# A change to a kernel

A Trainium2 kernel in Tile for eight cores. Each change is traced through the code before it is run; then its result is given, and at the end why.

## The inputs

From the reference program:

~~~python
D_MODEL = 1024
BATCH = 1
SEQ = 512
DEPTH = 1
HEAD_DIM = 64
HEADS_PER_GROUP = D_MODEL // 2 // HEAD_DIM
ATTN_PATTERN = ((128, 1), (512, 4), (2048, 16))
N_ATTN_GROUPS = len(ATTN_PATTERN)
ATTN_WIDTH = HEADS_PER_GROUP * HEAD_DIM
QKV_GROUP_WIDTH = N_ATTN_GROUPS * ATTN_WIDTH
BLK = 128
SSM_WIDTH = D_MODEL // 2
SSM_GROUP = 16
SSM_GROUPS = SSM_WIDTH // SSM_GROUP
SSM_STATE = 64
DT_MIN = 1e-3
DT_MAX = 1e-1
D_FF = ((8 * D_MODEL + 3 * 256 - 1) // (3 * 256)) * 256
EPS = 1e-6
IN_COLS = 3 * QKV_GROUP_WIDTH + SSM_WIDTH + 2 * D_MODEL
SPLIT_POINTS = (QKV_GROUP_WIDTH, 2 * QKV_GROUP_WIDTH, 3 * QKV_GROUP_WIDTH,
                3 * QKV_GROUP_WIDTH + SSM_WIDTH, 3 * QKV_GROUP_WIDTH + SSM_WIDTH + D_MODEL)
kernel_name = "hybrid_gated_dilated_attn_s5_swiglu"
~~~

The reference program's inputs, by name, type and shape, before any split over the cores:

~~~text
x: bfloat16 [1, 512, 1024]
g_mix: bfloat16 [1, 1024]
w_in: bfloat16 [1, 1024, 7168]
g_q: bfloat16 [1, 64]
g_k: bfloat16 [1, 64]
w_attn_proj: bfloat16 [1, 512, 1024]
lambda_re: bfloat16 [1, 32, 64]
lambda_im: bfloat16 [1, 32, 64]
log_dt: bfloat16 [1, 32]
b_re: bfloat16 [1, 32, 64, 16]
b_im: bfloat16 [1, 32, 64, 16]
c_re: bfloat16 [1, 32, 16, 64]
c_im: bfloat16 [1, 32, 16, 64]
d_skip: bfloat16 [1, 512]
w_glu_a: bfloat16 [1, 512, 1024]
w_glu_b: bfloat16 [1, 512, 1024]
w_out: bfloat16 [1, 1024, 1024]
g_ffn: bfloat16 [1, 1024]
w_ffn_gate: bfloat16 [1, 1024, 2816]
w_ffn_up: bfloat16 [1, 1024, 2816]
w_ffn_down: bfloat16 [1, 2816, 1024]
~~~

## The kernel

This version passes the check below.

~~~python
import math
from concourse import mybir
import concourse.bass as bass
BF = mybir.dt.bfloat16
F32 = mybir.dt.float32
FR = mybir.dt.float32r
I32 = mybir.dt.int32
ALU = mybir.AluOpType
ACT = mybir.ActivationFunctionType
AX = mybir.AxisListType
GR = [list(range(8))]
EPS = 1e-6
NEG = -1.0e30
MAGIC = 12582912.0
TWO_PI = 6.283185
def input_shard_spec():
    c8 = ("core_a", "core_b", "hbm")
    return {
        "lambda_re": (None, c8, None),
        "lambda_im": (None, c8, None),
        "log_dt": (None, c8),
        "b_re": (None, c8, None, None),
        "b_im": (None, c8, None, None),
        "c_re": (None, c8, None, None),
        "c_im": (None, c8, None, None),
        "d_skip": (None, c8),
        "w_ffn_gate": (None, None, c8),
        "w_ffn_up": (None, None, c8),
        "w_ffn_down": (None, c8, None),
    }
def kernel(tc, ins, outs):
    nc = tc.nc
    V, S, G, T, SP = nc.vector, nc.scalar, nc.gpsimd, nc.tensor, nc.sync
    pid = SP.partition_id()
    with (
        tc.sbuf_pool(name="sb", bufs=1) as sb,
        tc.sbuf_pool(name="wk", bufs=2) as wk,
        tc.psum_pool(name="ps", bufs=1) as psp,
        tc.manual_schedule(engines={mybir.EngineType.Activation, mybir.EngineType.PE, mybir.EngineType.DVE, mybir.EngineType.Pool}),
    ):
        def ps(bank, dt=F32, shape=None, name="ps"):
            return psp.tile(shape or [128, 512], dt, name=name, tag=f"b{bank}")
        def mm(out, lhsT, rhs, start, stop):
            T.matmul(out, lhsT=lhsT, rhs=rhs, start=start, stop=stop, skip_group_check=True)
        x = ins["x"][0]
        w_in = ins["w_in"][0]
        S.preload_act_table_set("natural_log_exp_and_others")
        ones = sb.tile([128, 128], BF, name="ones")
        V.memset(ones[:], 1.0)
        wup = ps(7, name="wup")
        for i in range(22):
            mm(wup[:, 0:128], ones[:], ones[:], True, True)
        def sm(name, shape=(128, 4), dt=F32, **kw):
            return sb.tile(list(shape), dt, name=name, **kw)
        def tt(out, a, b, op, e=V):
            e.tensor_tensor(out=out, in0=a, in1=b, op=op)
        def ts(out, a, s1, s2, o0, o1=None, e=V):
            if o1 is None:
                e.tensor_scalar(out=out, in0=a, scalar1=s1, scalar2=None, op0=o0)
            else:
                e.tensor_scalar(out=out, in0=a, scalar1=s1, scalar2=s2, op0=o0, op1=o1)
        xt = sb.tile([128, 4, 1024], BF, name="xt")
        rowA = sb.tile([8, 128], BF, name="rowA")
        rowB = sb.tile([8, 2, 64], BF, name="rowB")
        rowC = sb.tile([12, 2, 64], BF, name="rowC")
        for i in range(4):
            (SP if i % 2 == 0 else S).dma_start(out=xt[:, i, :], in_=x[i * 128:(i + 1) * 128, :])
        ident = sb.tile([128, 128], BF, name="ident")
        G.affine_select(out=ident[:], in_=ones[:], pattern=[[-1, 128]], compare_op=ALU.is_equal, fill=0.0, base=0, channel_multiplier=1)
        ldt = sb.tile([128, 4], BF, name="ldt")
        b1 = sb.tile([128, 4, 16], BF, name="b1")
        b2 = sb.tile([128, 4, 16], BF, name="b2")
        c1 = sb.tile([64, 128], BF, name="c1")
        c2 = sb.tile([64, 128], BF, name="c2")
        with nc.allow_non_contiguous_dma(reason="small parameter vectors"):
            G.dma_start(out=rowA[:], in_=ins["g_mix"][0].rearrange("(a p) -> a p", p=128))
            G.dma_start(out=rowB[0:4], in_=ins["lambda_re"][0].unsqueeze(1).to_broadcast([4, 2, 64]))
            G.dma_start(out=rowB[4:8], in_=ins["lambda_im"][0].unsqueeze(1).to_broadcast([4, 2, 64]))
            G.dma_start(out=ldt[:], in_=ins["log_dt"][0:1, :].to_broadcast([128, 4]))
            G.dma_start(out=rowC[2:3], in_=ins["g_q"][0:1, :].unsqueeze(1).to_broadcast([1, 2, 64]))
            G.dma_start(out=rowC[3:4], in_=ins["g_k"][0:1, :].unsqueeze(1).to_broadcast([1, 2, 64]))
            G.dma_start(out=b1[0:64], in_=ins["b_re"][0].rearrange("g p c -> p g c"))
            G.dma_start(out=b1[64:128], in_=ins["b_im"][0].rearrange("g p c -> p g c"))
            G.dma_start(out=c1[:, 0:64], in_=ins["c_re"][0].rearrange("g c p -> (g c) p"))
            G.dma_start(out=c1[:, 64:128], in_=ins["c_im"][0].rearrange("g c p -> (g c) p"))
            G.dma_start(out=rowC[0:2].rearrange("j a b -> j (a b)").rearrange("j (t q) -> j t q", t=4),
                        in_=ins["d_skip"][0].rearrange("(j q) -> j q", j=2).unsqueeze(1).to_broadcast([2, 4, 32]))
            G.dma_start(out=rowC[4:12], in_=ins["g_ffn"][0].rearrange("(a p) -> a p", p=128).rearrange("a (u v) -> a u v", u=2))
        wraw = sb.tile([128, 8, 10, 64], BF, name="wraw")
        wsrc = w_in[:, 0:5120].rearrange("(a p) (b e c) -> p a b e c", p=128, b=10, e=8)
        for k in range(8):
            SP.dma_start(out=wraw[:, k], in_=wsrc[:, k, :, bass.ds(pid, 1), :].rearrange("p b e c -> p b (e c)"))
        wG = sb.tile([128, 2, 8, 128], BF, name="wG")
        p128 = SP.snap(pid * 128)
        for j in range(2):
            SP.dma_start(out=wG[:, j], in_=w_in[:, bass.ds(p128 + 5120 + 1024 * j, 128)].rearrange("(a p) c -> p a c", p=128))
        xo = sb.tile([64, 1024], BF, name="xo")
        SP.dma_start(out=xo[:], in_=x[bass.ds(pid * 64, 64), :])
        wGb = sb.tile([128, 4, 1024], BF, name="wGb")
        wGl = sb.tile([128, 4, 1024], BF, name="wGl")
        wAt = sb.tile([128, 4, 1024], BF, name="wAt")
        SP.dma_start(out=wAt[:], in_=ins["w_attn_proj"][0].rearrange("(r p) c -> p r c", p=128))
        SP.dma_start(out=wGb[:], in_=ins["w_glu_b"][0].rearrange("(r p) c -> p r c", p=128))
        SP.dma_start(out=wGl[:], in_=ins["w_glu_a"][0].rearrange("(r p) c -> p r c", p=128))
        wO = sb.tile([128, 8, 1024], BF, name="wO")
        SP.dma_start(out=wO[:], in_=ins["w_out"][0].rearrange("(a p) c -> p a c", p=128))
        wFg = sb.tile([128, 8, 352], BF, name="wFg")
        wFu = sb.tile([128, 8, 352], BF, name="wFu")
        SP.dma_start(out=wFg[:], in_=ins["w_ffn_gate"][0].rearrange("(a p) c -> p a c", p=128))
        SP.dma_start(out=wFu[:], in_=ins["w_ffn_up"][0].rearrange("(a p) c -> p a c", p=128))
        wFd = sb.tile([128, 3, 1024], BF, name="wFd")
        SP.dma_start(out=wFd[:, 0:2, :], in_=ins["w_ffn_down"][0, 0:256, :].rearrange("(a p) c -> p a c", p=128))
        SP.dma_start(out=wFd[0:96, 2, :], in_=ins["w_ffn_down"][0, 256:352, :])
        oblk = sb.tile([128, 128], BF, name="oblk")
        V.memset(oblk[:], 0.0)
        V.memset(oblk[0:64, 0:64], 1.0)
        V.memset(oblk[64:128, 64:128], 1.0)
        epst = sb.tile([128, 3], F32, name="epst")
        V.memset(epst[:, 0:1], EPS)
        V.memset(epst[:, 1:2], EPS * EPS)
        V.memset(epst[:, 2:3], math.pi / 2)
        zer = sb.tile([128, 256], BF, name="zer")
        V.memset(zer[:], 0.0)
        vv0 = sb.tile([128, 4, 128], BF, name="vv0")
        vv = sb.tile([128, 4, 2, 128], BF, name="vv")
        V.memset(vv0[:, :, 64:128], 1.0)
        V.memset(vv[:, :, :, 64:128], 1.0)
        Wp = sb.tile([128, 2, 7, 32], BF, name="Wp")
        V.memset(Wp[:], 0.0)
        Wz = sb.tile([128, 2, 4, 4, 32], BF, name="Wz")
        V.memset(Wz[:], 0.0)
        pw = sm("pw", (128, 5, 2, 4))
        V.memset(pw[:, 0, 0], 1.0)
        V.memset(pw[:, 0, 1], 0.0)
        identf = sb.tile([128, 128], F32, name="identf")
        identr = sb.tile([128, 128], FR, name="identr")
        V.tensor_copy(identf[:], ident[:])
        V.tensor_copy(identr[:], identf[:])
        kio = sm("kio", (128, 128))
        G.iota(kio[:], [[1, 128]], base=0, channel_multiplier=0, allow_small_or_imprecise_dtypes=True)
        gi = sm("gi", (128, 1), I32)
        G.iota(gi[:], [[0, 1]], base=0, channel_multiplier=1)
        di = sb.tile([128, 128], I32, name="di")
        G.iota(di[:], [[1, 128]], base=128, channel_multiplier=-1)
        one1 = sb.tile([1, 1], F32, name="one1")
        V.memset(one1[:], 1.0)
        xR = sb.tile([128, 8, 512], FR, name="xR")
        xB = sb.tile([128, 8, 512], BF, name="xB")
        ss = sm("ss")
        junk = sb.tile([128, 1024], BF, name="junk")
        dt_ = sm("dt_")
        def sqr(i):
            S.activation(out=junk[:], in_=xt[:, i, :], func=ACT.Square, accum_out=ss[:, i:i + 1])
        sqr(0)
        for i in range(4):
            pt = ps(i, BF, [128, 8, 128], name="pt")
            for k in range(8):
                T.transpose(pt[:, k, :], xt[:, i, k * 128:(k + 1) * 128], ident[:])
            if i % 2 == 0:
                V.tensor_copy(xR[:, :, i * 128:(i + 1) * 128], pt[:])
            else:
                S.copy(xR[:, :, i * 128:(i + 1) * 128], pt[:])
                if i == 1:
                    sqr(1)
            G.tensor_copy(xB[:, :, i * 128:(i + 1) * 128], xR[:, :, i * 128:(i + 1) * 128].bitcast(F32))
        S.activation(out=dt_[:], in_=ldt[:], func=ACT.Exp)
        S.preload_act_table_set("silu_and_others")
        sqr(2)
        sqr(3)
        V.tensor_scalar(out=di[:], in0=di[:], scalar1=3, scalar2=None, op0=ALU.bitwise_and)
        ts(gi[:], gi[:], 4, 1, ALU.arith_shift_right, ALU.bitwise_and)
        for i in range(8):
            mm(wup[:], ones[:], xt[:, i % 4, 0:512], True, True)
        pp = ps(4, BF, [128, 8], name="pp")
        T.transpose(pp[:], rowA[:], ident[0:8, 0:8])
        pp2 = ps(5, BF, [128, 8], name="pp2")
        T.transpose(pp2[:], rowB[:].rearrange("r a b -> r (a b)"), ident[0:8, 0:8])
        gmix = sb.tile([128, 8], F32, name="gmix")
        V.tensor_copy(gmix[:], pp[:])
        mT0 = sb.tile([128, 256], BF, name="mT0")
        G.affine_select(out=mT0[:], in_=zer[:, 0:256], pattern=[[1, 256]], compare_op=ALU.is_ge, fill=NEG, base=0, channel_multiplier=-1)
        G.affine_select(out=mT0[:], in_=mT0[:], pattern=[[-1, 256]], compare_op=ALU.is_ge, fill=NEG, base=128, channel_multiplier=1)
        mN0 = mT0
        mS1 = sb.tile([128, 128], BF, name="mS1")
        G.affine_select(out=mS1[:], in_=zer[:, 0:128], pattern=[[-1, 128]], compare_op=ALU.is_ge, fill=NEG, base=0, channel_multiplier=1)
        mT1 = sb.tile([128, 128], BF, name="mT1")
        G.affine_select(out=mT1[:], in_=zer[:, 0:128], pattern=[[1, 128]], compare_op=ALU.is_ge, fill=NEG, base=0, channel_multiplier=-1)
        m4 = sb.tile([128, 128], F32, name="m4")
        mS2 = sb.tile([128, 128], BF, name="mS2")
        mT2 = sb.tile([128, 128], BF, name="mT2")
        mg, nmg = sm("mg", (128, 3)), sm("nmg", (128, 2))
        G.tensor_copy(m4[:], di[:])
        ts(m4[:], m4[:], 0.0, NEG, ALU.is_gt, ALU.mult, G)
        tt(mS2[:], m4[:], mS1[:], ALU.add, G)
        tt(mT2[:], m4[:], mT1[:], ALU.add, G)
        G.tensor_copy(mg[:, 1:2], gi[:])
        ts(mg[:, 0:1], mg[:, 1:2], -1.0, 1.0, ALU.mult, ALU.add, G)
        ts(nmg[:], mg[:, 0:2], -1.0, None, ALU.mult, None, G)
        def frac(out, a, tmp, e=V):
            ts(tmp, a, MAGIC, MAGIC, ALU.add, ALU.subtract, e)
            tt(out, a, tmp, ALU.subtract, e)
        prb_ = sb.tile([128, 8], F32, name="prb_")
        prc_ = sb.tile([128, 12], F32, name="prc_")
        lr, li = prb_[:, 0:4], prb_[:, 4:8]
        dsk, gq, gffn = prc_[:, 0:2], prc_[:, 2:4], prc_[:, 4:12]
        gC = sm("gC", (128, 1))
        Lr, th, tmp, phi = sm("Lr"), sm("th"), sm("tmp"), sm("phi")
        ang, tmp3 = sm("ang", (128, 4, 4)), sm("tmp3", (128, 4, 4))
        ph4 = ang[:, 3]
        trg, th2 = sm("trg", (128, 3, 4)), sm("th2")
        rt = sm("rt", (128, 4, 128))
        rt2 = sm("rt2", (128, 4, 128))
        rt3 = sm("rt3", (128, 4, 128))
        def prelim(i):
            if i == 0:
                V.tensor_copy(prb_[:], pp2[:])
                tt(Lr[:], lr, dt_[:], ALU.mult)
                tt(th[:], li, dt_[:], ALU.mult)
                ts(phi[:], th[:], 1.0 / (2 * math.pi), None, ALU.mult)
            elif i == 1:
                frac(phi[:], phi[:], tmp[:])
                ts(ang[:, 0], phi[:], 0.5, None, ALU.mult)
                V.tensor_copy(ang[:, 1], phi[:])
            elif i == 2:
                ts(ang[:, 2], phi[:], 0.25, None, ALU.add)
                ts(ang[:, 3], phi[:], 4.0, None, ALU.mult)
                frac(ang[:], ang[:], tmp3[:])
                S.activation(out=th2[:], in_=Lr[:], func=ACT.Tanh, scale=0.5)
                S.activation(out=trg[:], in_=ang[:, 0:3], func=ACT.Sin, scale=TWO_PI)
                S.preload_act_table_set("natural_log_exp_and_others")
                tt(rt[:], kio[:].unsqueeze(1).to_broadcast([128, 4, 128]), ph4.unsqueeze(2).to_broadcast([128, 4, 128]), ALU.mult, G)
                frac(rt2[:], rt[:], rt3[:], G)
        sh, sn, cs = trg[:, 0], trg[:, 1], trg[:, 2]
        em1, mag, nr, den, ta = sm("em1"), sm("mag"), sm("nr"), sm("den"), sm("ta")
        ni = pw[:, 1, 1]
        cc = sm("cc", (128, 2, 4))
        tp2 = sm("tp2", (128, 2, 4))
        tp3 = sm("tp3", (128, 2, 4))
        q4 = sm("q4", (128, 4, 2, 4))
        tq = sm("tq", (128, 4, 4))
        cr_b = cc[:, 0:1, :].to_broadcast([128, 4, 4])
        ci_b = cc[:, 1:2, :].to_broadcast([128, 4, 4])
        rho = sm("rho")
        def powers(n):
            a, b = pw[:, n - 1], pw[:, 1]
            tt(tp2[:], a, b[:, 0:1].to_broadcast([128, 2, 4]), ALU.mult)
            tt(tp3[:], a, b[:, 1:2].to_broadcast([128, 2, 4]), ALU.mult)
            tt(pw[:, n, 0], tp2[:, 0], tp3[:, 1], ALU.subtract)
            tt(pw[:, n, 1], tp2[:, 1], tp3[:, 0], ALU.add)
        steps = [
            lambda: (tt(den[:], lr, lr, ALU.mult), tt(ta[:], li, li, ALU.mult)),
            lambda: (tt(den[:], den[:], ta[:], ALU.add), V.reciprocal(den[:], den[:])),
            lambda: (ts(tmp[:], th2[:], -1.0, 1.0, ALU.mult, ALU.add), V.reciprocal(tmp[:], tmp[:])),
            lambda: (V.scalar_tensor_tensor(out=em1[:], in0=th2[:], scalar=2.0, in1=tmp[:], op0=ALU.mult, op1=ALU.mult), ts(mag[:], em1[:], 1.0, None, ALU.add)),
            lambda: (tt(pw[:, 1, 0], mag[:], cs, ALU.mult), tt(pw[:, 1, 1], mag[:], sn, ALU.mult)),
            lambda: (tt(nr[:], em1[:], cs, ALU.mult), tt(tmp[:], sh, sh, ALU.mult)),
            lambda: (V.scalar_tensor_tensor(out=nr[:], in0=tmp[:], scalar=-2.0, in1=nr[:], op0=ALU.mult, op1=ALU.add), tt(cc[:, 1], ni, lr, ALU.mult)),
            lambda: (tt(cc[:, 0], nr[:], lr, ALU.mult), tt(ta[:], ni, li, ALU.mult)),
            lambda: (tt(cc[:, 0], cc[:, 0], ta[:], ALU.add), tt(ta[:], nr[:], li, ALU.mult)),
            lambda: (tt(cc[:, 1], cc[:, 1], ta[:], ALU.subtract), tt(cc[:], cc[:], den[:].unsqueeze(1).to_broadcast([128, 2, 4]), ALU.mult)),
            lambda: powers(2),
            lambda: powers(3),
            lambda: (tt(q4[:, :, 0], pw[:, 0:4, 0], cr_b, ALU.mult), tt(tq[:], pw[:, 0:4, 1], ci_b, ALU.mult)),
            lambda: (tt(q4[:, :, 0], q4[:, :, 0], tq[:], ALU.subtract), tt(q4[:, :, 1], pw[:, 0:4, 1], cr_b, ALU.mult)),
            lambda: (tt(tq[:], pw[:, 0:4, 0], ci_b, ALU.mult), tt(q4[:, :, 1], q4[:, :, 1], tq[:], ALU.add)),
            lambda: (ts(b2[0:64], b1[64:128], -1.0, None, ALU.mult), V.tensor_copy(b2[64:128], b1[0:64])),
            lambda: powers(4),
            lambda: (tt(rho[:], mag[:], mag[:], ALU.mult), tt(rho[:], rho[:], rho[:], ALU.mult)),
        ]
        def run(n):
            for _ in range(n):
                if steps:
                    steps.pop(0)()
        rsn = sm("rsn")
        rsr = sm("rsr", dt=FR)
        sse = sm("sse", dt=BF)
        rB = sm("rB", (128, 512))
        rs4 = sm("rs4")
        wR = sb.tile([128, 8, 6, 64], FR, name="wR")
        pz = [ps((6, 7, 0)[j], name=f"pz{j}") for j in range(3)]
        pvu, pv1, prb = ps(1, name="pvu"), ps(2, name="pv1"), ps(4, name="prb")
        pu, pv0 = pvu[:, 0:256], pvu[:, 256:512]
        def wqk(k):
            wv = wraw[:, k, 0:6, :].rearrange("p (h b) c -> p h b c", h=2)
            ts(wR[:, k, 0:4].rearrange("p (h b) c -> p h b c", h=2), wv[:, :, 0:2], gmix[:, k:k + 1], None, ALU.mult)
            ts(wR[:, k, 4:6], wv[:, :, 2], gmix[:, k:k + 1], None, ALU.mult)
        def mqk(k):
            for j in range(3):
                mm(pz[j][:], wR[:, k, 2 * j:2 * j + 2, :], xR[:, k, :], k == 0, k == 7)
        def wvu(k):
            S.activation(out=wraw[:, k, 6:10, :], in_=wraw[:, k, 6:10, :], func=ACT.Identity, scale=gmix[:, k:k + 1])
        def mvu(k):
            for j in range(2):
                for t in range(4):
                    mm(pu[32 * t:32 * t + 32, j * 128:(j + 1) * 128], wraw[:, k, 9, 32 * j:32 * j + 32], xB[:, k, t::4], k == 0 and j == 0, k == 7)
            for b in range(4):
                mm(pv0[:, b * 64:(b + 1) * 64], xB[:, k, b * 128:(b + 1) * 128], wraw[:, k, 6, :], False, k == 7)
            for r in range(4):
                mm(pv1[:, r * 128:(r + 1) * 128], xB[:, k, r::4], wraw[:, k, 7:9, :], k == 0 and r == 0, k == 7)
        for k in range(8):
            wqk(k)
            mqk(k)
            if k < 4:
                wvu(k)
            if 2 <= k <= 4:
                prelim(k - 2)
            if k >= 5:
                run(2)
        S.activation(out=rsn[:], in_=ss[:], func=ACT.Ln, bias=epst[:, 0:1], scale=1.0 / 1024)
        S.activation(out=rsr[:], in_=rsn[:], func=ACT.Exp, scale=-0.5)
        S.activation(out=rsn[:], in_=rsn[:], func=ACT.Exp, scale=-0.5)
        ts(sse[:], ss[:], 64.0 * EPS / 1024, None, ALU.mult)
        wvu(4)
        wvu(5)
        ppc = ps(5, BF, [128, 12], name="ppc")
        T.transpose(ppc[:], rowC[:].rearrange("r a b -> r (a b)"), ident[0:12, 0:12])
        V.tensor_copy(prc_[:], ppc[:])
        V.tensor_copy(gC[0:64], gq[0:64, 0:1])
        V.tensor_copy(gC[64:128], gq[64:128, 1:2])
        for w in (1, 0):
            tt(wG[:, w], wG[:, w], gmix.unsqueeze(2).to_broadcast([128, 8, 128]), ALU.mult, G)
        sq = [sb.tile([128, 512], BF, name=f"sq{j}") for j in range(3)]
        rq = [sb.tile([128, 512], F32, name=f"rq{j}") for j in range(3)]
        pss = [None] * 3
        def n_sq(j):
            S.activation(out=sq[j][:], in_=pz[j][:], func=ACT.Square)
        def n_pss(j):
            pss[j] = ps((5, 3, 5)[j], name="pss")
            mm(pss[j][:], oblk[:], sq[j][:], True, False)
            for i in range(4):
                mm(pss[j][:, i * 128:(i + 1) * 128], sse[:, i:i + 1].to_broadcast([128, 128]), ident[:], False, i == 3)
        def n_ln(j):
            S.activation(out=rq[j][:], in_=pss[j][:], func=ACT.Ln, bias=epst[:, 1:2], scale=1.0 / 64)
        def n_ex(j):
            S.activation(out=rq[j][:], in_=rq[j][:], func=ACT.Exp, scale=-0.5)
        pgs = [None, None]
        def gates(j):
            pgs[j] = ps((3, 7)[j], name="pg")
            for k in range(8):
                mm(pgs[j][:], wG[:, 1 - j, k, :], xB[:, k, :], k == 0, k == 7)
        gz = sb.tile([128, 2, 512], F32, name="gz")
        n_sq(0)
        n_sq(1)
        n_pss(0)
        n_ln(0)
        mvu(0)
        n_sq(2)
        n_pss(1)
        n_ln(1)
        n_ex(0)
        n_ex(1)
        for i in range(4):
            mm(prb[:, i * 128:(i + 1) * 128], rsr[:, i:i + 1].to_broadcast([128, 128]), identr[:], True, True)
        V.tensor_copy(rB[:], prb[:])
        mvu(1)
        n_pss(2)
        n_ln(2)
        n_ex(2)
        wvu(6)
        wvu(7)
        S.preload_act_table_set("silu_and_others")
        mvu(2)
        mvu(3)
        mvu(4)
        run(20)
        ssmt = sb.tile([128, 4, 5, 4, 16], F32, name="ssmt", tag="xt")
        va, vb, w1, w2 = (ssmt[:, i] for i in range(4))
        bc5 = lambda t, n: t.unsqueeze(1).to_broadcast([128, n, 4, 16])
        Vj = sb.tile([128, 2, 4, 32], BF, name="Vj")
        tt(va[:, 0:4], bc5(b1[:], 4), q4[:, :, 0, :].unsqueeze(3).to_broadcast([128, 4, 4, 16]), ALU.mult, G)
        tt(vb[:, 0:4], bc5(b2[:], 4), q4[:, :, 1, :].unsqueeze(3).to_broadcast([128, 4, 4, 16]), ALU.mult, G)
        for n in range(4):
            tt(Vj[:, :, 3 - n, :], va[:, n].rearrange("p (j g) c -> p j (g c)", j=2), vb[:, n].rearrange("p (j g) c -> p j (g c)", j=2), ALU.add, G)
        ts(c1[:, 64:128], c1[:, 64:128], -1.0, None, ALU.mult, None, G)
        G.tensor_copy(c2[:, 0:64], c1[:, 64:128])
        ts(c2[:, 64:128], c1[:, 0:64], -1.0, None, ALU.mult, None, G)
        qk = []
        for j in range(2):
            t = sb.tile([128, 512], FR, name=f"qk{j}")
            V.scalar_tensor_tensor(out=t[:], in0=pz[j][:], scalar=gq[:, j:j + 1], in1=rq[j][:], op0=ALU.mult, op1=ALU.mult)
            qk.append(t)
        q2 = sb.tile([64, 512], FR, name="q2")
        k2 = sb.tile([64, 512], FR, name="k2")
        qT = [qk[0][0:64], qk[0][64:128], q2[:]]
        kT = [qk[1][0:64], qk[1][64:128], k2[:]]
        mx0 = sm("mx0", dt=BF)
        mx = sm("mx", (128, 2, 4))
        p0s = []
        for hb in range(2):
            p0 = ps(6 + hb, name="p0")
            for b in (2 * hb, 2 * hb + 1):
                c0, k0 = (128, 0) if b == 0 else (0, (b - 1) * 128)
                o = p0[:, (b % 2) * 256 + c0:(b % 2) * 256 + 256]
                mm(o, qT[0][:, b * 128:(b + 1) * 128], kT[0][:, k0:(b + 1) * 128], b % 2 == 0, False)
                mm(o, ident[:], mN0[:, c0:256], False, b % 2 == 1)
            p0s.append(p0)
        p1s = [ps(5, name="p1")]
        for r in range(4):
            mm(p1s[0][:, r * 128:(r + 1) * 128], qT[1][:, r::4], kT[1][:, r::4], r == 0, False)
        mm(p1s[0][:].rearrange("p (r k) -> p r k", r=4), ident[:], mS1[:].unsqueeze(1).to_broadcast([128, 4, 128]), False, True)
        pr4 = ps(3, name="pr4")
        for r in range(4):
            mm(pr4[:, r:r + 1], rB[0:1, r::4], one1[:], True, True)
        mvu(5)
        V.tensor_reduce(out=mx0[:, 0:1], in_=p0s[0][:, 128:256], axis=AX.X, op=ALU.max)
        V.tensor_reduce(out=mx0[:, 1:2], in_=p0s[0][:, 256:512], axis=AX.X, op=ALU.max)
        V.scalar_tensor_tensor(out=q2[:], in0=pz[2][0:64], scalar=gC[0:64], in1=rq[2][0:64], op0=ALU.mult, op1=ALU.mult)
        V.scalar_tensor_tensor(out=k2[:], in0=pz[2][64:128], scalar=gC[64:128], in1=rq[2][64:128], op0=ALU.mult, op1=ALU.mult)
        V.tensor_copy(rs4[:], pr4[:, 0:4])
        p1s.append(ps(4, name="p1"))
        for r in range(4):
            mm(p1s[1][:, r * 128:(r + 1) * 128], qT[2][:, r::4], kT[2][:, r::4], r == 0, False)
        mm(p1s[1][:].rearrange("p (r k) -> p r k", r=4), ident[:], mS2[:].unsqueeze(1).to_broadcast([128, 4, 128]), False, True)
        V.tensor_reduce(out=mx0[:, 2:4], in_=p0s[1][:].rearrange("p (b k) -> p b k", b=2), axis=AX.X, op=ALU.max)
        for g in (1, 2):
            V.tensor_reduce(out=mx[:, g - 1, :], in_=p1s[g - 1][:].rearrange("p (r k) -> p r k", r=4), axis=AX.X, op=ALU.max)
        pts = []
        def scores_t(g):
            if g == 0:
                for hb in range(2):
                    p0 = ps((0, 6)[hb], name="pt0")
                    first = True
                    for kb in (2 * hb, 2 * hb + 1):
                        n = 256 if kb < 3 else 128
                        o = p0[:, (kb - 2 * hb) * 256:(kb - 2 * hb) * 256 + n]
                        mm(o, kT[0][:, kb * 128:(kb + 1) * 128], qT[0][:, kb * 128:kb * 128 + n], first, False)
                        first = False
                        mm(o, ident[:], mT0[:, 0:n], False, False)
                    pts.append(p0)
            else:
                p1 = ps((None, 7, 5)[g], name="pt1")
                for r in range(4):
                    mm(p1[:, r * 128:(r + 1) * 128], kT[g][:, r::4], qT[g][:, r::4], r == 0, False)
                mm(p1[:].rearrange("p (r k) -> p r k", r=4), ident[:], (mT1, mT2)[g - 1][:].unsqueeze(1).to_broadcast([128, 4, 128]), False, False)
                pts.append(p1)
        mx2 = sm("mx2")
        nM = sb.tile([128, 4], BF, name="nM")
        tt(mx2[:], mx[:, 0], mx[:, 1], ALU.max)
        pm = ps(7, name="pm")
        for b in range(4):
            for r in range(4):
                mm(pm[32 * b:32 * b + 32, r:r + 1], ident[:, r::4], mx0[:, b:b + 1], True, True)
        tt(mx2[:], pm[:, 0:4], mx2[:], ALU.max)
        ts(nM[:], mx2[:], -1.0, None, ALU.mult)
        ptr = ps(3, BF, [128, 3, 128], name="ptr")
        pe_ = ptr[:, 2].rearrange("p (a c) -> p a c", a=2)
        T.transpose(pe_[:, 0], c1[:], ident[0:64, 0:64])
        T.transpose(pe_[:, 1], c2[:], ident[0:64, 0:64])
        pv = ptr[:, 0:2]
        for j in range(2):
            T.transpose(pv[:, j], Vj[:, j].rearrange("p t q -> p (t q)"), ident[:])
        E = sm("E", (128, 2, 4, 16))
        V.tensor_copy(E[:].rearrange("p a g c -> p a (g c)"), pe_)
        are = pw[:, :, 0, :].unsqueeze(3).to_broadcast([128, 5, 4, 16])
        aim = pw[:, :, 1, :].unsqueeze(3).to_broadcast([128, 5, 4, 16])
        tt(w1, bc5(E[:, 0], 5), are, ALU.mult, G)
        tt(va, bc5(E[:, 1], 5), aim, ALU.mult, G)
        tt(w1, w1, va, ALU.add, G)
        tt(w2, bc5(E[:, 1], 5), are, ALU.mult, G)
        tt(vb, bc5(E[:, 0], 5), aim, ALU.mult, G)
        tt(w2, w2, vb, ALU.subtract, G)
        for j in range(2):
            G.tensor_copy(Wp[:, j, 3:7, :], w1[:, 0:4, 2 * j:2 * j + 2, :].rearrange("p n g c -> p n (g c)"))
        for wi, w_ in enumerate((w1, w2)):
            for g2 in range(2):
                G.tensor_copy(Wz[:, wi, g2::2, :, 16 * g2:16 * g2 + 16], w_[:, 1:5, g2::2, :].rearrange("p n j c -> p j n c"))
        scores_t(0)
        mvu(6)
        mvu(7)
        scores_t(1)
        scores_t(2)
        tt(vv0[:, :, 0:64], pv0[:, 0:256].rearrange("p (b e) -> p b e", b=4), rsn[:].unsqueeze(2).to_broadcast([128, 4, 64]), ALU.mult)
        tt(vv[:, :, :, 0:64], pv1[:].rearrange("p (r g e) -> p r g e", r=4, g=2),
           rs4[:].unsqueeze(2).unsqueeze(3).to_broadcast([128, 4, 2, 64]), ALU.mult)
        U = sb.tile([128, 2, 128], BF, name="U")
        for t in range(4):
            q = slice(32 * t, 32 * t + 32)
            tt(U[q], pu[q, 0:256].rearrange("p (j k) -> p j k", j=2), rB[q, t::4].unsqueeze(1).to_broadcast([32, 2, 128]), ALU.mult)
        WS = sb.tile([128, 4, 2, 128], BF, name="WS")
        for j in range(2):
            for g2 in range(2):
                g = 2 * j + g2
                ts(WS[:, g, 0, :], pv[:, j], mg[:, g2:g2 + 1], None, ALU.mult)
                ts(WS[:, g, 1, 0:64], pv[:, j, 64:128], mg[:, g2:g2 + 1], None, ALU.mult)
                ts(WS[:, g, 1, 64:128], pv[:, j, 0:64], nmg[:, g2:g2 + 1], None, ALU.mult)
        d0 = sm("d0", (128, 4, 128), tag="rq2")
        V.tensor_copy(d0[:], rho[:].unsqueeze(2).to_broadcast([128, 4, 128]))
        V.memset(d0[:, :, 0:1], 0.0)
        rsin = sb.tile([128, 4, 128], BF, name="rsin")
        rcos = sb.tile([128, 4, 128], BF, name="rcos")
        S.activation(out=rt[:], in_=rt2[:], func=ACT.Abs)
        S.activation(out=rsin[:], in_=rt2[:], func=ACT.Sin, scale=TWO_PI)
        S.activation(out=rcos[:], in_=rt[:], func=ACT.Sin, scale=-TWO_PI, bias=epst[:, 2:3])
        S.preload_act_table_set("natural_log_exp_and_others")
        aA = sb.tile([64, 512], BF, name="aA")
        aS = sb.tile([128, 512], BF, name="aS")
        P0 = sb.tile([128, 4, 256], BF, name="P0")
        P1s = []
        for hb in range(2):
            for kb in (2 * hb, 2 * hb + 1):
                n = 256 if kb < 3 else 128
                o = pts[hb][:, (kb - 2 * hb) * 256:(kb - 2 * hb) * 256 + n]
                for r in range(4):
                    mm(o[:, r::4], nM[:, r:r + 1].to_broadcast([128, 128]), ident[:, 32 * kb:32 * kb + n // 4], False, True)
            n = 512 if hb == 0 else 384
            S.activation(out=P0[:, 2 * hb:2 * hb + 2, :].rearrange("p a q -> p (a q)")[:, 0:n], in_=pts[hb][:, 0:n], func=ACT.Exp, scale=0.125)
        for g in (1, 2):
            for r in range(4):
                mm(pts[1 + g][:, r * 128:(r + 1) * 128], nM[:, r:r + 1].to_broadcast([128, 128]), ident[:], False, True)
            P1 = wk.tile([128, 4, 128], BF, name="P1")
            S.activation(out=P1[:].rearrange("p r q -> p (r q)"), in_=pts[1 + g][:], func=ACT.Exp, scale=0.125)
            P1s.append(P1)
        po = ps(4, name="po")
        for kb in range(4):
            n = 256 if kb < 3 else 128
            mm(po[:, kb * 128:kb * 128 + n], vv0[:, kb, :], P0[:, kb, 0:n], kb == 0, False)
        for g in (1, 2):
            for r in range(4):
                mm(po[:, r::4], vv[:, r, g - 1, :], P1s[g - 1][:, r, :], False, g == 2 and r == 3)
        rden = sb.tile([64, 512], F32, name="rden", tag="rq0")
        S.activation(out=rden[:], in_=po[64:128, :], func=ACT.Ln)
        S.activation(out=rden[:], in_=rden[:], func=ACT.Exp, scale=-1.0)
        S.preload_act_table_set("gelu_apprx_tanh_and_others")
        s1 = ps(0, name="s1")
        s2 = ps(6, name="s2")
        for g in range(4):
            mm(s1[:, g * 128:(g + 1) * 128], WS[:, g, 0, :], U[:, g // 2, :], True, True)
            mm(s2[:, g * 128:(g + 1) * 128], WS[:, g, 1, :], U[:, g // 2, :], True, True)
        z1 = sb.tile([128, 512], BF, name="z1")
        z2 = sb.tile([128, 512], BF, name="z2")
        z3 = sb.tile([128, 512], BF, name="z3")
        fl = lambda t: t[:].rearrange("p g k -> p (g k)")
        gates(0)
        pzz = ps(2, name="pzz")
        for j in range(2):
            for t in range(4):
                mm(pzz[32 * t:32 * t + 32, 128 * j:128 * j + 128], Vj[:, j, 3, :], Wp[:, j, 3 - t:7 - t, :].rearrange("p n q -> p (n q)"), True, True)
        gates(1)
        tt(z1[:], s1[:], fl(rcos), ALU.mult)
        tt(z2[:], s2[:], fl(rsin), ALU.mult)
        tt(z1[:], z1[:], z2[:], ALU.add)
        V.tensor_tensor(out=aA[:], in0=po[0:64, :], in1=rden[:], op=ALU.mult)
        RA = sb.tile([64, 8, 64], BF, name="RA")
        with tc.collective(replica_groups=GR, shared_outs=[RA[:]], sems=1, stream="a") as c:
            n = c.remote_dma_broadcast_einops(RA[:], aA[:], remote_sem=c.sems[0], rearrange="R p (S f) -> S p R f", sizes=dict(S=8))
            c.wait_inc(c.sems[0], n, acquire=[RA[:]])
        V.tensor_tensor_scan(z3[:], fl(d0), z1[:], 0.0, ALU.mult, ALU.add)
        Tz = sb.tile([128, 2, 4, 32], BF, name="Tz")
        tzf = sm("tzf", (128, 2, 4, 32))
        V.tensor_tensor(out=tzf[:].rearrange("p j t (g c) -> p (j t) g c", g=2), in0=pzz[:, 0:256].rearrange("p (t g c) -> p t g c", t=8, g=2),
                        in1=mg[:, 0:2].unsqueeze(1).unsqueeze(3).to_broadcast([128, 8, 2, 16]), op=ALU.mult)
        Pc = sb.tile([128, 4, 128], BF, name="Pc")
        Psn = sb.tile([128, 4, 128], BF, name="Psn")
        tt(fl(Pc), z3[:], fl(rcos), ALU.mult)
        tt(fl(Psn), z3[:], fl(rsin), ALU.mult)
        for j in range(2):
            V.scalar_tensor_tensor(out=Tz[:, j].rearrange("p t q -> p (t q)"), in0=ident[:], scalar=dsk[:, j:j + 1],
                                   in1=tzf[:, j].rearrange("p t q -> p (t q)"), op0=ALU.mult, op1=ALU.add)
        tg = sb.tile([128, 2, 512], BF, name="tg", tag="rq1")
        for j in range(2):
            tt(gz[:, j], pgs[j][:], rB[:], ALU.mult)
        py = ps(5, name="py")
        for t in range(4):
            for i, (g2, w_, p_) in enumerate(((0, 0, Pc), (1, 0, Pc), (0, 1, Psn), (1, 1, Psn))):
                if i == 0:
                    for j in range(2):
                        o = py[64 + 32 * j:96 + 32 * j, :].rearrange("p (k t) -> p t k", t=4)
                        mm(o[:, t, :], Tz[:, j, t, :], U[:, j, :], t == 0, False)
                for j in range(2):
                    o = py[64 + 32 * j:96 + 32 * j, :].rearrange("p (k t) -> p t k", t=4)
                    mm(o[:, t, 1:128], Wz[:, w_, 2 * j + g2, t, :], p_[:, 2 * j + g2, 0:127], False, t == 3)
        RK = sb.tile([128, 2, 4, 64], BF, name="RK")
        ea = RA[:].rearrange("p (a two) f -> p two a f", two=2)
        S.copy(RK[0:64, 0], ea[:, 0])
        S.copy(RK[64:128, 0], ea[:, 1])
        S.activation(out=tg[:, 0], in_=gz[:, 0], func=ACT.Tanh, scale=0.5)
        S.activation(out=aS[64:128, :], in_=py[64:128, :], func=ACT.Gelu_apprx_tanh)
        RY = sb.tile([128, 8, 64], BF, name="RY")
        with tc.collective(replica_groups=GR, shared_outs=[RY[64:128]], sems=1, stream="y") as c:
            n = c.remote_dma_broadcast_einops(RY[64:128], aS[64:128, :], remote_sem=c.sems[0], rearrange="R p (S f) -> S p R f", sizes=dict(S=8))
            c.wait_inc(c.sems[0], n, acquire=[RY[64:128]])
        S.activation(out=tg[:, 1], in_=gz[:, 1], func=ACT.Tanh, scale=0.5)
        ts(tg[:], tg[:], 0.5, 0.5, ALU.mult, ALU.add)
        RG = sb.tile([128, 8, 2, 64], BF, name="RG")
        with tc.collective(replica_groups=GR, shared_outs=[RG[:]], sems=1, stream="g") as c:
            n = c.remote_dma_broadcast_einops(RG[:], tg[:], remote_sem=c.sems[0], rearrange="R p a (S f) -> S p R a f", sizes=dict(S=8))
            c.wait_inc(c.sems[0], n, acquire=[RG[:]])
        ey = RY[64:128].rearrange("p (a two) f -> p two a f", two=2)
        pb, pa, pA = ps(6, name="pb"), ps(1, name="pa"), ps(0, name="pA")
        def proj(p_, w_, h):
            for j in range(8):
                for r in range(4):
                    mm(p_[:, j * 64:(j + 1) * 64], w_[:, r, j * 128:(j + 1) * 128], RK[:, h, r, :], r == 0, r == 3)
        v8 = lambda t: t.rearrange("p (j f) -> p j f", j=8)
        p2 = ps(2, name="p2")
        def out_proj(src, last):
            for j in range(8):
                for k in range(8):
                    mm(p2[:, j * 64:(j + 1) * 64], wO[:, k, j * 128:(j + 1) * 128], src[:, k, :], False, last and k == 7)
        for j in range(8):
            mm(p2[:, j * 64:(j + 1) * 64], xo[:, j * 128:(j + 1) * 128], ident[0:64, 0:64], j == 0, False)
        proj(pA, wAt, 0)
        V.tensor_copy(RK[0:64, 1], ey[:, 0])
        V.tensor_copy(RK[64:128, 1], ey[:, 1])
        proj(pa, wGl, 1)
        proj(pb, wGb, 1)
        g2_ = sb.tile([128, 8, 64], BF, name="g2_")
        tt(g2_[:], RG[:, :, 1, :], v8(pA[:]), ALU.mult)
        out_proj(g2_, False)
        Tb = sm("Tb", (128, 512), BF)
        S.activation(out=Tb[:], in_=pb[:], func=ACT.Tanh, scale=0.5)
        S.preload_act_table_set("natural_log_exp_and_others")
        ga = sb.tile([128, 8, 64], BF, name="ga")
        V.scalar_tensor_tensor(out=ga[:], in0=v8(pa[:]), scalar=0.5, in1=RG[:, :, 0, :], op0=ALU.mult, op1=ALU.mult)
        g1 = sb.tile([128, 8, 64], BF, name="g1")
        V.scalar_tensor_tensor(out=g1[:], in0=v8(Tb[:]), scalar=1.0, in1=ga[:], op0=ALU.add, op1=ALU.mult)
        out_proj(g1, True)
        mixT = sb.tile([128, 8, 64], BF, name="mixT")
        tt(mixT[:], g1[:], g2_[:], ALU.add)
        sq2 = sb.tile([128, 8, 64], BF, name="sq2")
        S.activation(out=sq2[:], in_=v8(p2[:]), func=ACT.Square)
        x2T = sb.tile([128, 8, 64], F32, name="x2T", tag="rt")
        tt(x2T[:], v8(p2[:]), gffn.unsqueeze(2).to_broadcast([128, 8, 64]), ALU.mult)
        pq = ps(3, name="pq")
        for j in range(8):
            mm(pq[:, 0:64], ones[:], sq2[:, j, :], j == 0, j == 7)
        r2 = sm("r2", (128, 64))
        S.activation(out=r2[:], in_=pq[:, 0:64], func=ACT.Ln, bias=epst[:, 0:1], scale=1.0 / 1024)
        S.activation(out=r2[:], in_=r2[:], func=ACT.Exp, scale=-0.5)
        S.preload_act_table_set("silu_and_others")
        h2T = sb.tile([128, 8, 64], BF, name="h2T")
        H2t = sb.tile([128, 2, 8, 4, 64], BF, name="H2t", tag="xB")
        H2 = [H2t[:, h] for h in range(2)]
        for h in range(2):
            q = slice(4 * h, 4 * h + 4)
            tt(h2T[:, q], x2T[:, q], r2[:].unsqueeze(1).to_broadcast([128, 4, 64]), ALU.mult)
            with tc.collective(replica_groups=GR, shared_outs=[H2[h]], sems=1, stream="ga"[h]) as c:
                n = c.remote_dma_broadcast_einops(H2[h], h2T[:, q], remote_sem=c.sems[0], repeat="R p a f -> S p R a f")
                c.wait_inc(c.sems[0], n, acquire=[H2[h]])
        pf = ps(4, name="pf")
        for k in range(9):
            for h in range(2):
                o = pf[64 * h:64 * h + 64, :].rearrange("p (a c) -> p a c", a=2)
                if k < 8:
                    mm(o, mixT[:, k, :], wO[:, k, :].rearrange("p (a b c) -> p b a c", a=2, b=2)[:, h], k == 0, False)
                else:
                    mm(o, ident[0:64, 0:64], xo[:].rearrange("p (a b c) -> p b a c", a=2, b=2)[:, h], False, False)
        aT = sb.tile([128, 3, 512], BF, name="aT")
        pgu = [[ps(b, name="pgt"), ps(b1_, name="pup")] for b, b1_ in ((0, 1), (5, 6), (7, 3))]
        for h in range(2):
            for f in range(3):
                m = 128 if f < 2 else 96
                for p_, w_ in zip(pgu[f], (wFg, wFu)):
                    for k in range(4):
                        mm(p_[0:m, :], w_[:, 4 * h + k, f * 128:f * 128 + m], H2[h][:, :, k, :], h == 0 and k == 0, h == 1 and k == 3)
                if h == 1:
                    sg = wk.tile([128, 512], BF, name="sg")
                    S.activation(out=sg[0:m], in_=pgu[f][0][0:m], func=ACT.Silu)
                    V.tensor_tensor(out=aT[0:m, f, :], in0=sg[0:m], in1=pgu[f][1][0:m], op=ALU.mult)
        part = [sb.tile([128, 8, 256], BF, name=f"part{a}", tag="wR" if a else "xt") for a in range(2)]
        Rx = sb.tile([128, 4, 8, 256], BF, name="Rx", tag="xR")
        RP = [Rx[:, a] for a in range(2)]
        RO = [Rx[:, 2 + a] for a in range(2)]
        fin = sb.tile([128, 512], BF, name="fin")
        def down(a):
            for sp in range(4):
                pd = ps((2, 0, 1, 5)[sp], name="pd")
                for s_ in range(2):
                    s = 2 * sp + s_
                    for f in range(3):
                        m = 128 if f < 2 else 96
                        for h in range(2):
                            c0 = 512 * a + 256 * h
                            mm(pd[64 * h:64 * h + 64, 256 * s_:256 * s_ + 256], aT[0:m, f, s * 64:(s + 1) * 64], wFd[0:m, f, c0:c0 + 256], s_ == 0 and f == 0, f == 2)
                dst = part[a][:, 2 * sp:2 * sp + 2, :].rearrange("p s c -> p (s c)")
                if sp % 2:
                    V.tensor_copy(dst, pd[:])
                else:
                    S.copy(dst, pd[:])
            with tc.collective(replica_groups=GR, shared_outs=[RP[a]], sems=1, stream="ga"[a]) as c:
                n = c.remote_dma_broadcast_einops(RP[a], part[a][:], remote_sem=c.sems[0], rearrange="R p S f -> S p R f")
                c.wait_inc(c.sems[0], n, acquire=[RP[a]])
        def finish(a):
            q = slice(256 * a, 256 * a + 256)
            for r in range(8):
                mm(pf[:, q], ident[:], RP[a][:, r, :], False, r == 7)
            V.tensor_copy(fin[:, q], pf[:, q])
            with tc.collective(replica_groups=GR, shared_outs=[RO[a]], sems=1, stream="y" if a else "f") as c:
                n = c.remote_dma_broadcast_einops(RO[a], fin[:, q], remote_sem=c.sems[0], repeat="R p f -> S p R f")
                c.wait_inc(c.sems[0], n, acquire=[RO[a]])
            for h in range(2):
                c0 = 512 * a + 256 * h
                (SP if h == 0 else S).dma_start(out=outs[0][0, :, c0:c0 + 256].rearrange("(r t) c -> t r c", t=64),
                                                in_=RO[a][64 * h:64 * h + 64, :, :])
        down(0)
        down(1)
        finish(0)
        finish(1)
~~~

## The check

Each version is built for the chip and then run in the instruction-level simulator with its race detector on. The run must end, and the outputs must be finite and agree with the reference within bounds. A version can fail by a data race, a semaphore race, a deadlock, NaN or inf, wrong values, a read of memory that it has not written, or a refusal by the build. The simulator fills memory that was never written with NaN and refuses most reads of bytes that still belong to an earlier tile. Tile gives a tile its slot at its first write; tiles of one tag take their slots in the order in which the code first writes them, while other ready work may be reordered; a deadlock over slots is found when the kernel is built.

## Change 1, to the kernel above

~~~diff
--- before.py
+++ after.py
@@ -162,7 +162,6 @@
                 S.copy(xR[:, :, i * 128:(i + 1) * 128], pt[:])
                 if i == 1:
                     sqr(1)
-            G.tensor_copy(xB[:, :, i * 128:(i + 1) * 128], xR[:, :, i * 128:(i + 1) * 128].bitcast(F32))
         S.activation(out=dt_[:], in_=ldt[:], func=ACT.Exp)
         S.preload_act_table_set("silu_and_others")
         sqr(2)
@@ -177,6 +176,10 @@
         T.transpose(pp2[:], rowB[:].rearrange("r a b -> r (a b)"), ident[0:8, 0:8])
         gmix = sb.tile([128, 8], F32, name="gmix")
         V.tensor_copy(gmix[:], pp[:])
+        for k in (4, 6):
+            tt(xB[:, k:k + 2, :], xR[:, k:k + 2, :].bitcast(F32), gmix[:, k:k + 2].unsqueeze(2).to_broadcast([128, 2, 512]), ALU.mult, G)
+        def xb(k):
+            S.activation(out=xB[:, k, :], in_=xR[:, k, :].bitcast(F32), func=ACT.Identity, scale=gmix[:, k:k + 1])
         mT0 = sb.tile([128, 256], BF, name="mT0")
         G.affine_select(out=mT0[:], in_=zer[:, 0:256], pattern=[[1, 256]], compare_op=ALU.is_ge, fill=NEG, base=0, channel_multiplier=-1)
         G.affine_select(out=mT0[:], in_=mT0[:], pattern=[[-1, 256]], compare_op=ALU.is_ge, fill=NEG, base=128, channel_multiplier=1)
@@ -263,7 +266,6 @@
             lambda: (tt(q4[:, :, 0], pw[:, 0:4, 0], cr_b, ALU.mult), tt(tq[:], pw[:, 0:4, 1], ci_b, ALU.mult)),
             lambda: (tt(q4[:, :, 0], q4[:, :, 0], tq[:], ALU.subtract), tt(q4[:, :, 1], pw[:, 0:4, 1], cr_b, ALU.mult)),
             lambda: (tt(tq[:], pw[:, 0:4, 0], ci_b, ALU.mult), tt(q4[:, :, 1], q4[:, :, 1], tq[:], ALU.add)),
-            lambda: (ts(b2[0:64], b1[64:128], -1.0, None, ALU.mult), V.tensor_copy(b2[64:128], b1[0:64])),
             lambda: powers(4),
             lambda: (tt(rho[:], mag[:], mag[:], ALU.mult), tt(rho[:], rho[:], rho[:], ALU.mult)),
         ]
@@ -287,12 +289,9 @@
         def mqk(k):
             for j in range(3):
                 mm(pz[j][:], wR[:, k, 2 * j:2 * j + 2, :], xR[:, k, :], k == 0, k == 7)
-        def wvu(k):
-            S.activation(out=wraw[:, k, 6:10, :], in_=wraw[:, k, 6:10, :], func=ACT.Identity, scale=gmix[:, k:k + 1])
         def mvu(k):
-            for j in range(2):
-                for t in range(4):
-                    mm(pu[32 * t:32 * t + 32, j * 128:(j + 1) * 128], wraw[:, k, 9, 32 * j:32 * j + 32], xB[:, k, t::4], k == 0 and j == 0, k == 7)
+            for t in range(4):
+                mm(pu[64 * (t % 2):64 * (t % 2) + 64, (t // 2) * 128:(t // 2) * 128 + 128], wraw[:, k, 9, :], xB[:, k, t::4], k == 0 and t < 2, k == 7)
             for b in range(4):
                 mm(pv0[:, b * 64:(b + 1) * 64], xB[:, k, b * 128:(b + 1) * 128], wraw[:, k, 6, :], False, k == 7)
             for r in range(4):
@@ -300,25 +299,28 @@
         for k in range(8):
             wqk(k)
             mqk(k)
-            if k < 4:
-                wvu(k)
+            if k == 0:
+                xb(0)
+                xb(1)
             if 2 <= k <= 4:
                 prelim(k - 2)
-            if k >= 5:
-                run(2)
+            if k in (5, 6):
+                run(3)
         S.activation(out=rsn[:], in_=ss[:], func=ACT.Ln, bias=epst[:, 0:1], scale=1.0 / 1024)
         S.activation(out=rsr[:], in_=rsn[:], func=ACT.Exp, scale=-0.5)
         S.activation(out=rsn[:], in_=rsn[:], func=ACT.Exp, scale=-0.5)
         ts(sse[:], ss[:], 64.0 * EPS / 1024, None, ALU.mult)
-        wvu(4)
-        wvu(5)
+        xb(2)
+        xb(3)
         ppc = ps(5, BF, [128, 12], name="ppc")
         T.transpose(ppc[:], rowC[:].rearrange("r a b -> r (a b)"), ident[0:12, 0:12])
         V.tensor_copy(prc_[:], ppc[:])
         V.tensor_copy(gC[0:64], gq[0:64, 0:1])
         V.tensor_copy(gC[64:128], gq[64:128, 1:2])
-        for w in (1, 0):
-            tt(wG[:, w], wG[:, w], gmix.unsqueeze(2).to_broadcast([128, 8, 128]), ALU.mult, G)
+        for i in range(4):
+            mm(prb[:, i * 128:(i + 1) * 128], rsr[:, i:i + 1].to_broadcast([128, 128]), identr[:], True, True)
+        V.tensor_copy(rB[:], prb[:])
+        run(9)
         sq = [sb.tile([128, 512], BF, name=f"sq{j}") for j in range(3)]
         rq = [sb.tile([128, 512], F32, name=f"rq{j}") for j in range(3)]
         pss = [None] * 3
@@ -342,31 +344,34 @@
         n_sq(0)
         n_sq(1)
         n_pss(0)
+        n_pss(1)
         n_ln(0)
-        mvu(0)
-        n_sq(2)
-        n_pss(1)
         n_ln(1)
         n_ex(0)
         n_ex(1)
-        for i in range(4):
-            mm(prb[:, i * 128:(i + 1) * 128], rsr[:, i:i + 1].to_broadcast([128, 128]), identr[:], True, True)
-        V.tensor_copy(rB[:], prb[:])
+        n_sq(2)
+        mvu(0)
+        pr4 = ps(4, name="pr4")
+        for r in range(4):
+            mm(pr4[:, r:r + 1], rB[0:1, r::4], one1[:], True, True)
         mvu(1)
+        mvu(2)
         n_pss(2)
         n_ln(2)
         n_ex(2)
-        wvu(6)
-        wvu(7)
         S.preload_act_table_set("silu_and_others")
-        mvu(2)
-        mvu(3)
-        mvu(4)
-        run(20)
+        qk = []
+        for j in range(2):
+            t = sb.tile([128, 512], FR, name=f"qk{j}")
+            V.scalar_tensor_tensor(out=t[:], in0=pz[j][:], scalar=gq[:, j:j + 1], in1=rq[j][:], op0=ALU.mult, op1=ALU.mult)
+            qk.append(t)
+        V.tensor_copy(rs4[:], pr4[:, 0:4])
         ssmt = sb.tile([128, 4, 5, 4, 16], F32, name="ssmt", tag="xt")
         va, vb, w1, w2 = (ssmt[:, i] for i in range(4))
         bc5 = lambda t, n: t.unsqueeze(1).to_broadcast([128, n, 4, 16])
         Vj = sb.tile([128, 2, 4, 32], BF, name="Vj")
+        ts(b2[0:64], b1[64:128], -1.0, None, ALU.mult, None, G)
+        G.tensor_copy(b2[64:128], b1[0:64])
         tt(va[:, 0:4], bc5(b1[:], 4), q4[:, :, 0, :].unsqueeze(3).to_broadcast([128, 4, 4, 16]), ALU.mult, G)
         tt(vb[:, 0:4], bc5(b2[:], 4), q4[:, :, 1, :].unsqueeze(3).to_broadcast([128, 4, 4, 16]), ALU.mult, G)
         for n in range(4):
@@ -374,11 +379,6 @@
         ts(c1[:, 64:128], c1[:, 64:128], -1.0, None, ALU.mult, None, G)
         G.tensor_copy(c2[:, 0:64], c1[:, 64:128])
         ts(c2[:, 64:128], c1[:, 0:64], -1.0, None, ALU.mult, None, G)
-        qk = []
-        for j in range(2):
-            t = sb.tile([128, 512], FR, name=f"qk{j}")
-            V.scalar_tensor_tensor(out=t[:], in0=pz[j][:], scalar=gq[:, j:j + 1], in1=rq[j][:], op0=ALU.mult, op1=ALU.mult)
-            qk.append(t)
         q2 = sb.tile([64, 512], FR, name="q2")
         k2 = sb.tile([64, 512], FR, name="k2")
         qT = [qk[0][0:64], qk[0][64:128], q2[:]]
@@ -398,20 +398,17 @@
         for r in range(4):
             mm(p1s[0][:, r * 128:(r + 1) * 128], qT[1][:, r::4], kT[1][:, r::4], r == 0, False)
         mm(p1s[0][:].rearrange("p (r k) -> p r k", r=4), ident[:], mS1[:].unsqueeze(1).to_broadcast([128, 4, 128]), False, True)
-        pr4 = ps(3, name="pr4")
-        for r in range(4):
-            mm(pr4[:, r:r + 1], rB[0:1, r::4], one1[:], True, True)
-        mvu(5)
+        mvu(3)
+        mvu(4)
         V.tensor_reduce(out=mx0[:, 0:1], in_=p0s[0][:, 128:256], axis=AX.X, op=ALU.max)
         V.tensor_reduce(out=mx0[:, 1:2], in_=p0s[0][:, 256:512], axis=AX.X, op=ALU.max)
+        V.tensor_reduce(out=mx0[:, 2:4], in_=p0s[1][:].rearrange("p (b k) -> p b k", b=2), axis=AX.X, op=ALU.max)
         V.scalar_tensor_tensor(out=q2[:], in0=pz[2][0:64], scalar=gC[0:64], in1=rq[2][0:64], op0=ALU.mult, op1=ALU.mult)
         V.scalar_tensor_tensor(out=k2[:], in0=pz[2][64:128], scalar=gC[64:128], in1=rq[2][64:128], op0=ALU.mult, op1=ALU.mult)
-        V.tensor_copy(rs4[:], pr4[:, 0:4])
         p1s.append(ps(4, name="p1"))
         for r in range(4):
             mm(p1s[1][:, r * 128:(r + 1) * 128], qT[2][:, r::4], kT[2][:, r::4], r == 0, False)
         mm(p1s[1][:].rearrange("p (r k) -> p r k", r=4), ident[:], mS2[:].unsqueeze(1).to_broadcast([128, 4, 128]), False, True)
-        V.tensor_reduce(out=mx0[:, 2:4], in_=p0s[1][:].rearrange("p (b k) -> p b k", b=2), axis=AX.X, op=ALU.max)
         for g in (1, 2):
             V.tensor_reduce(out=mx[:, g - 1, :], in_=p1s[g - 1][:].rearrange("p (r k) -> p r k", r=4), axis=AX.X, op=ALU.max)
         pts = []
@@ -442,6 +439,7 @@
                 mm(pm[32 * b:32 * b + 32, r:r + 1], ident[:, r::4], mx0[:, b:b + 1], True, True)
         tt(mx2[:], pm[:, 0:4], mx2[:], ALU.max)
         ts(nM[:], mx2[:], -1.0, None, ALU.mult)
+        run(4)
         ptr = ps(3, BF, [128, 3, 128], name="ptr")
         pe_ = ptr[:, 2].rearrange("p (a c) -> p a c", a=2)
         T.transpose(pe_[:, 0], c1[:], ident[0:64, 0:64])
@@ -465,17 +463,11 @@
             for g2 in range(2):
                 G.tensor_copy(Wz[:, wi, g2::2, :, 16 * g2:16 * g2 + 16], w_[:, 1:5, g2::2, :].rearrange("p n j c -> p j n c"))
         scores_t(0)
+        scores_t(1)
+        mvu(5)
         mvu(6)
         mvu(7)
-        scores_t(1)
         scores_t(2)
-        tt(vv0[:, :, 0:64], pv0[:, 0:256].rearrange("p (b e) -> p b e", b=4), rsn[:].unsqueeze(2).to_broadcast([128, 4, 64]), ALU.mult)
-        tt(vv[:, :, :, 0:64], pv1[:].rearrange("p (r g e) -> p r g e", r=4, g=2),
-           rs4[:].unsqueeze(2).unsqueeze(3).to_broadcast([128, 4, 2, 64]), ALU.mult)
-        U = sb.tile([128, 2, 128], BF, name="U")
-        for t in range(4):
-            q = slice(32 * t, 32 * t + 32)
-            tt(U[q], pu[q, 0:256].rearrange("p (j k) -> p j k", j=2), rB[q, t::4].unsqueeze(1).to_broadcast([32, 2, 128]), ALU.mult)
         WS = sb.tile([128, 4, 2, 128], BF, name="WS")
         for j in range(2):
             for g2 in range(2):
@@ -486,6 +478,14 @@
         d0 = sm("d0", (128, 4, 128), tag="rq2")
         V.tensor_copy(d0[:], rho[:].unsqueeze(2).to_broadcast([128, 4, 128]))
         V.memset(d0[:, :, 0:1], 0.0)
+        tt(vv0[:, :, 0:64], pv0[:, 0:256].rearrange("p (b e) -> p b e", b=4), rsn[:].unsqueeze(2).to_broadcast([128, 4, 64]), ALU.mult)
+        tt(vv[:, :, :, 0:64], pv1[:].rearrange("p (r g e) -> p r g e", r=4, g=2),
+           rs4[:].unsqueeze(2).unsqueeze(3).to_broadcast([128, 4, 2, 64]), ALU.mult)
+        U = sb.tile([128, 2, 128], BF, name="U")
+        for t in range(4):
+            for j in range(2):
+                q, i0 = slice(32 * t, 32 * t + 32), 64 * (t % 2) + 32 * j
+                tt(U[q, j], pu[i0:i0 + 32, (t // 2) * 128:(t // 2) * 128 + 128], rB[i0:i0 + 32, t::4], ALU.mult)
         rsin = sb.tile([128, 4, 128], BF, name="rsin")
         rcos = sb.tile([128, 4, 128], BF, name="rcos")
         S.activation(out=rt[:], in_=rt2[:], func=ACT.Abs)
~~~

### Trace

1. The diff, in order:
   - the per-block GpSimd cast into `xB` goes;
   - `tt(xB[:, k:k + 2, :] ...)` for k = 4, 6 on GpSimd and `xb(k)` on ScalarE come in, both scaling by `gmix`;
   - the `b2` step leaves `steps`;
   - `wvu` goes, and `mvu` writes `pu` with M = 64;
   - in the k loop, `xb(0)`, `xb(1)` and `run(3)` at k = 5, 6;
   - `xb(2)`, `xb(3)` replace `wvu(4)`, `wvu(5)`;
   - the `wG` scaling goes;
   - `prb`/`rB` move up, and `run(9)` comes in behind them;
   - `n_pss(1)`, `n_sq(2)` and the `mvu` calls are reordered;
   - `pr4` moves from bank 3 to bank 4;
   - `qk` and `rs4` move up;
   - `b2` is made on GpSimd;
   - the `mx0` reduce of `p0s[1]` moves up;
   - `run(4)` comes after `nM`;
   - `scores_t(1)` goes before `mvu(5)`;
   - `vv0`, `vv` and `U` move behind `d0`, and `U` takes eight instructions.

2. Is every `xB` chunk written before it is read? GpSimd writes 4:6 and 6:8. ScalarE writes 0 and 1 at k = 0, then 2 and 3 after the loop. That gives all eight, each of 512 columns. The first reader is `mvu(0)`, later in the code than every writer, and `gates` is later still. The source `xR` is complete after the i loop, and `gmix` is copied from `pp` just above the new GpSimd lines. The operands are SBUF only, fp32 in and bf16 out, so GpSimd may take them. All chunks are covered.

3. Is gamma applied exactly once? Before, `wraw[:, k, 6:10]` and `wG` carried it and `xB` was plain. Now `xB` carries it, and both weights are raw. The users of `xB` are `mvu` and `gates`, with no third. The query and key path uses `wR` times plain `xR`, with gamma in `wR`. Indices agree: row p of chunk k takes `gmix[p, k]` in both forms. Only bf16 rounding differs.

4. `mvu` in bank 1, k = 0:
   - t = 0 writes partitions 0-63, columns 0-127, start True.
   - t = 1 writes 64-127, columns 0-127, start True.
   - t = 2 writes 0-63, columns 128-255, start False.
   - t = 3 writes 64-127, columns 128-255, start False.
   - `pv0` writes columns 256-511, start False.

   Could a start erase a sum? The Trainium skill's PSUM page says a first matmul clears the bits of the whole bank on the quadrants it writes. t = 0 clears quadrants 0 and 1, t = 1 clears 2 and 3, and neither touches the other's quadrants. t = 2, t = 3 and `pv0` then find clear bits and overwrite. For k = 3 and k = 7 no start is set, so all add. Output starts are 0 and 64, M = 64, and `wraw[:, k, 9, :]` has 64 columns. The sums are sound.

5. Does `U` unpack that layout? Row 64(t%2)+32j+q of `pu`, columns 128(t//2)+k, holds channel 32j+q at time 4k+t. The target is `U[32t+q, j, k]`.
   - t = 0, j = 0: source 0-31, columns 0-127, target 0-31.
   - t = 1, j = 1: i0 = 96, columns 0-127, target 32-63.
   - t = 3, j = 1: i0 = 96, columns 128-255, target 96-127.

   These match the old contents. `in1` is `rB[i0:i0 + 32, t::4]`, at the same start partition as the PSUM input. `rB` is equal on all partitions, since its lhsT is broadcast along M. One input is PSUM and one SBUF, which VectorE takes. All 128 rows and both j are written before `s1`, `s2` and `py` read them.

6. Steps count. The list now has 17 entries: ten up to the `cc` scaling, `powers(2)`, `powers(3)`, three for `q4`, `powers(4)`, `rho`. `run(3)` twice gives 6, `run(9)` gives 15, and `run(4)` runs the last two. `th2` and `trg` come from `prelim(2)` at k = 4, before the first step at k = 5. `q4` (entries 13 to 15) is ready before `va` and `vb` on GpSimd. `pw[:, 4]` is written before the GpSimd products over `are`, and `rho` before `d0`. Nothing is read early.

7. `b2` on GpSimd: `ts(b2[0:64], b1[64:128], ...)` and the reverse copy. Both halves are written before `vb`. They shift by 64 partitions, SBUF to SBUF, with starts 0 and 64. The skill's GPSIMD page warns that a Pool instruction reading what a different core wrote needs a semaphore wait. Here `vb` reads `b2` through tracked tiles, two Pool instructions behind the first write and with `va` in between. The tile framework records the read-after-write and makes the wait. So that race closes.

8. Bank 4: `pp`, `prb`, `pr4`, `p1s[1]`, `po`. `pp` is read by `gmix`, `prb` by `rB`, and `pr4` by `rs4`. Could the PE wait on a VectorE copy that itself waits on the PE? `pr4` waits for the `rB` copy, which needs `prb` matmuls issued earlier. `p1s[1]` waits for `rs4`, which sits behind `qk`. `qk` needs `rq[0]` and `rq[1]`, both fed by matmuls before `mvu(0)`. There is no cycle.

9. Banks 5 and 3. Bank 5 goes `pp2`, `ppc`, `pss[0]`, `pss[2]`, `p1s[0]`. `n_pss(2)` needs `n_ln(0)` and `n_sq(2)`; ScalarE issues both without needing `mvu`. `pss[1]` holds bank 3 until `n_ln(1)`, then `ptr`, then `pgs[0]`. `n_pss(1)` directly behind `n_pss(0)` needs only `sq[1]`, which precedes both Ln calls.

10. Banks 7 and 0. `scores_t(1)` in bank 7 follows `pm`, whose reader `tt(mx2...)` comes first. `scores_t(0)` in bank 0 follows `pz[2]`, read by `q2` and `k2`. The reduce of `p0s[1]` moves ahead of `q2`, and its matmuls precede `mvu(3)` without needing `q2`.

11. VectorE tail: `WS` waits for `ptr`, which needs `Vj` from GpSimd and `c1`, `c2`. GpSimd needs only `q4`, `b1` and the slot of `xt`, whose readers are long past. `vv0` then waits for `mvu(7)`. The PE reaches `mvu(7)` past `ptr` and `scores_t(1)`, neither needing `vv0`. `pzz` in bank 2 waits for `vv`, issued earlier on VectorE. The exponentials, `po` and `s1` come behind `mvu(7)`, with no back edge.

12. ScalarE functions: `xb(0)` and `xb(1)` run Identity where `wvu` ran it, and `xb(2)`, `xb(3)` do so under the log and exp set, as `wvu(4)` did. The Square of `n_sq(2)` stays under that same set, before the silu preload.

13. Weighing: the new layout of `pu` is the riskiest access. It is closed by `k == 0 and t < 2`, which clears each quadrant once, and by `i0 = 64 * (t % 2) + 32 * j`. The partition-shifting GpSimd writes of `b2` leave a small doubt about the builder. No fault was found, and a pass is expected.

Verdict before the run: it passes the check (chance of passing: 88 in 100).

### Result

The version passed the check.

## Why change 1 passed

A near version read memory that it had not written, or went out of bounds:

~~~text
concourse.bass_interp.WorkerFailure: Worker process crashed during simulation: 1 (exit code 1), 2 (exit code 1), 3 (exit code 1), 4 (exit code 1), 5 (exit code 1), 6 (exit code 1), 7 (exit code 1), 8 (exit code 1)
Worker 1 raised RuntimeError: Attempt to read data for sbuf tensor pw_207 (id: 34) accessed memory that's partially uninitialized
(The other workers' errors are in this exception's `raised`, and on stderr.)
~~~

From that version to this one:

~~~diff
--- before.py
+++ after.py
@@ -440,4 +440,5 @@
         tt(mx2[:], pm[:, 0:4], mx2[:], ALU.max)
         ts(nM[:], mx2[:], -1.0, None, ALU.mult)
+        run(4)
         ptr = ps(3, BF, [128, 3, 128], name="ptr")
         pe_ = ptr[:, 2].rearrange("p (a c) -> p a c", a=2)
@@ -462,5 +463,4 @@
             for g2 in range(2):
                 G.tensor_copy(Wz[:, wi, g2::2, :, 16 * g2:16 * g2 + 16], w_[:, 1:5, g2::2, :].rearrange("p n j c -> p j n c"))
-        run(4)
         scores_t(0)
         scores_t(1)
~~~

The easiest place to break is `pw`, whose slot 4 is filled from a queue of deferred steps. The old kernel emptied that queue with `run(20)` before any reader. The change deletes that line and spreads the work: without the `b2` entry the list has 17 entries, `run(3)` at k = 5 and 6 takes 6, and `run(9)` brings it to 15. `powers(4)` and the `rho` step remain.

GpSimd then reads all five slots, since `are = pw[:, :, 0, :]` and `aim` are broadcast to `[128, 5, 4, 16]`. The added `run(4)` just before `ptr = ps(3, ...)` issues `powers(4)` ahead of `tt(w1, bc5(E[:, 0], 5), are, ALU.mult, G)`.

The near version had that same `run(4)` after the `Wz` copies. Only slots 0 to 3 were then written at the first product, and its message names `pw` as "partially uninitialized". The message does not name the instruction; likely it is this first product over `are`. The rule comes from the check and the message: Tile orders a read behind writes already in the code and cannot supply one that comes later.

In the new `pu` layout, `k == 0 and t < 2` starts each quadrant once, by the Trainium skill's zero-region rule on the PSUM page, and `i0` maps the rows back.

The trace in hindsight. The forecast was right. Step 6 decided it: 6, 15, then the last two steps, with `pw[:, 4]` written before its readers; the near version failed there. Step 13 ranked `pu` as riskiest instead.

Step 7: "two Pool instructions behind the first write" is false: the order is `ts`, copy, `va`, `vb`, so three; two behind the copy.
Step 9: "needs only `sq[1]`" is false: `n_pss(1)` also reads `sse`, written earlier, and takes bank 3.
Step 11: "GpSimd needs only `q4`, `b1` and the slot" is false: it also scales `c1`, loaded by DMA.
Step 8's bank list leaves out the later `pf`. Step 9's lists are short too: bank 5 also takes the tile of `scores_t(2)`, then `py`, a `pgt` and two `pd` tiles, and bank 3 later takes `pq` and a `pup`.

The pass settles the build doubt about `b2`. The Pool core hazard on the chip was not run; Tile's own wait is what covers it.

To carry over. When deferred steps are popped in counted batches and a full flush is removed, count the entries issued before each reader and compare the reader's full index range with the slots written by then.
